# A change to a kernel

A Trainium2 kernel in Tile for eight cores. Each change is traced through the code before it is run; then its result is given, and at the end why.

## The inputs

From the reference program:

~~~python
D_MODEL = 1024
BATCH = 1
SEQ = 256
DEPTH = 2
SGU_CHUNK = 128
SGU_GROUPS = 4
SGU_WIDTH = 512
SGU_GROUP_W = SGU_WIDTH // SGU_GROUPS
SSM_WIDTH = 512
SSM_GROUP = 16
SSM_GROUPS = SSM_WIDTH // SSM_GROUP
SSM_STATE = 64
DT_MIN = 0.001
DT_MAX = 0.1
ATT_HEADS = 8
HEAD_DIM = 64
ATT_WIDTH = ATT_HEADS * HEAD_DIM
MOBA_BLOCK = 256
MOBA_TOPK = 3
Q_CHUNK = 128
N_BRANCH = 3
IN_COLS = 2 * SGU_WIDTH + SSM_WIDTH + 3 * ATT_WIDTH + N_BRANCH * D_MODEL
D_FF = -(-8 * D_MODEL // (3 * 256)) * 256
DN_ALPHA = (2 * DEPTH) ** 0.25
DN_BETA = (8 * DEPTH) ** -0.25
LN_EPS = 1e-5
NEG_INF = -1e30
kernel_name = "gated_hybrid_gmlp_s5_moba_deepnorm"
~~~

The reference program's inputs, by name, type and shape, before any split over the cores:

~~~text
x: bfloat16 [1, 256, 1024]
w_in: bfloat16 [2, 1024, 6144]
sgu_ln_g: bfloat16 [2, 512]
sgu_ln_b: bfloat16 [2, 512]
sgu_w: bfloat16 [2, 4, 128, 128]
sgu_b: bfloat16 [2, 4, 128]
ssm_lambda_re: bfloat16 [2, 32, 64]
ssm_lambda_im: bfloat16 [2, 32, 64]
ssm_log_dt: bfloat16 [2, 32]
ssm_b_re: bfloat16 [2, 32, 64, 16]
ssm_b_im: bfloat16 [2, 32, 64, 16]
ssm_c_re: bfloat16 [2, 32, 16, 64]
ssm_c_im: bfloat16 [2, 32, 16, 64]
ssm_d: bfloat16 [2, 512]
glu_w: bfloat16 [2, 512, 512]
glu_b: bfloat16 [2, 512]
w_branch_a: bfloat16 [2, 512, 1024]
w_branch_b: bfloat16 [2, 512, 1024]
w_branch_c: bfloat16 [2, 512, 1024]
w_out: bfloat16 [2, 1024, 1024]
ln1_g: bfloat16 [2, 1024]
ln1_b: bfloat16 [2, 1024]
ffn_w1: bfloat16 [2, 1024, 2816]
ffn_w3: bfloat16 [2, 1024, 2816]
ffn_w2: bfloat16 [2, 2816, 1024]
ln2_g: bfloat16 [2, 1024]
ln2_b: bfloat16 [2, 1024]
~~~

## The kernel

This version passes the check below. Parts that the changes do not touch are left out, as marked.

~~~python
import numpy as np
import ml_dtypes
from concourse import bass, mybir
BF = mybir.dt.bfloat16
F = mybir.dt.float32
ALU = mybir.AluOpType
AF = mybir.ActivationFunctionType
X = mybir.AxisListType.X
ALL = ("core_a", "core_b", "hbm")
ALPHA = 4.0 ** 0.25
EPS = 1e-5
MAGIC = 12582912.0
TWO_PI = 6.2831845
HID = (118, 117, 117)
# ... lines 15 to 23 left out
def _consts():
# ... lines 25 to 33 left out
    mult = np.concatenate([np.arange(5), 4.0 * np.arange(64)]).astype(np.float32)
    mult = np.broadcast_to(mult, (128, 69))
    cb = np.concatenate([ident, tril_t, 2 * ident, mult], 1).astype(ml_dtypes.bfloat16)
    return cb, al.astype(ml_dtypes.bfloat16)
def kernel(tc, ins, outs):
    nc = tc.nc
    out = outs[0]
    V, S, T, G, D = nc.vector, nc.scalar, nc.tensor, nc.gpsimd, nc.sync
    cb_np, al_np = _consts()
    cb_d, al_d = nc.inline_tensor(cb_np, name="cb_d"), nc.inline_tensor(al_np, name="al_d")
    pid = D.partition_id()
    with tc.sbuf_pool(name="sb", bufs=1) as P, tc.psum_pool(name="ps", bufs=1) as PP:
        cnt = [0]
        loc = [None]
        def sb(shape, dt=F, name="t", pool=None):
            cnt[0] += 1
            if pool is None and loc[0] is not None:
                loc[0] += 1
                return P.tile(shape, dt, name=f"{name}_{cnt[0]}", tag=f"loc{loc[0]}", bufs=1)
            return (pool or P).tile(shape, dt, name=f"{name}_{cnt[0]}")
# ... lines 54 to 61 left out
        def psf(shape):
            cnt[0] += 1
            return view(PP.tile([128, 512], F, name=f"pf_{cnt[0]}", tag="pf", bufs=5), shape)
# ... lines 65 to 67 left out
        def dma(eng, out, in_, slow=False):
            eng.dma_start(out=out, in_=in_, **({"allow_slow_non_contiguous": True} if slow else {}))
        W = [dict() for _ in range(2)]
# ... lines 71 to 76 left out
        def pieces(l, nm):
# ... lines 78 to 86 left out
            elif nm == "glu":
                yield t[:], ins["glu_w"][l].rearrange("(p s) n -> p s n", s=4)
            elif nm in ("wa", "wb", "wc"):
                yield t[:], ins["w_branch_" + nm[1]][l].rearrange("(p s) n -> p s n", s=4)
            elif nm == "out":
                yield t[:], ins["w_out"][l].rearrange("(p s) n -> p s n", s=8)
            elif nm in ("ffn_w1", "ffn_w3"):
                src = ins[nm][l].rearrange("(k p) n -> p k n", p=128)
                for k in (0, 4):
                    yield t[:, k:k + 4, :], src[:, k:k + 4, :]
            else:
                rows = ins["ffn_w2"][l].rearrange("(R m) n -> R (m n)", m=352)
# ... lines 99 to 101 left out
                yield t[117:118, :, 0, :], rows[:, 351 * 128:352 * 128].unsqueeze(0)
        def load(l, *names, dep=None):
            for nm in names:
                for dst, src in pieces(l, nm):
                    if dep is not None and dst.shape[0] > 1:
                        G.tensor_copy(dst[0:1, 0, 0:1], dep)
                    D.dma_start(out=dst, in_=src)
# ... lines 109 to 131 stand in the diff
        D.dma_start(out=sgw[:], in_=ins["sgu_w"].rearrange("l o t s -> t (l o) s"))
        sgb = sb([1, 2, 128], BF, "sgb")
        D.dma_start(out=sgb[:], in_=ins["sgu_b"].rearrange("l o t -> o l t"))
        sgn = sb([128, 2, 2, 64], BF, "sgn")
# ... lines 136 to 144 stand in the diff
        gown = sb([128, 2, 2], BF, "gown")
        lnw = sb([128, 3, 2, 128], BF, "lnw")
        for v, pre in enumerate(("ln1", "ln2")):
            dma(D, gown[:, v, :], ins[f"{pre}_g"][:, bass.ds(pid * 128, 128)].rearrange("l c -> c l"), True)
            for i, sfx in enumerate("gb"):
                o = (v * 2 + i) * 16
                D.dma_start(out=lnr[o:o + 16, :], in_=ins[f"{pre}_{sfx}"].rearrange("l (k p) -> (l k) p", p=128))
        fgb = W[0]["ffn_w1"][:].rearrange("p k n -> p (k n)")[:, 0:2048].rearrange("p (i n) -> p i n", i=2)
# ... lines 153 to 156 left out
        scr = sb([1, 1], F, "scr")
        S.activation(scr[:], ones[0:1, 0:1], AF.Exp)
        ones_f = sb([128, 128], F, "ones_f")
        G.memset(ones_f[:], 1.0)
        mhalf = sb([128, 2])
        G.memset(mhalf[:], -0.5)
        AB = sb([128, 4, 4, 2, 32], BF, "AB")
        QA = sb([128, 4, 5, 2, 32], BF, "QA")
        G.memset(AB[:], 0.0)
# ... lines 166 to 173 left out
        def warm(n, src=None):
            src = wtile[:] if src is None else src
            for _ in range(n):
                T.matmul(wps[:, 0:256], lhsT=wtile[0:src.shape[0], 0:128], rhs=src, start=True, stop=True)
# ... lines 178 to 184 left out
        def xcopy(h, k4, eng):
            (eng.copy if eng is S else eng.tensor_copy)(xT[:, k4 * 4:k4 * 4 + 4, h * 128:(h + 1) * 128], xpt[h, k4])
        dt, gb, ri = sb([128, 4]), sb([64, 2]), sb([128, 2, 4])
        x1, x2, x3 = sb([128, 4]), sb([128, 4]), sb([128, 4])
# ... lines 189 to 194 left out
        def prep_c():
# ... lines 196 to 204 left out
        def prep_common():
            bc5 = lambda a: a.unsqueeze(2).to_broadcast([128, 4, 5])
            m5 = mult[:, 0:5].unsqueeze(1).to_broadcast([128, 4, 5])
            S.activation(dt[:], ldb[:], AF.Exp)
            G.tensor_tensor(x3[:], lrb[:], dt[:], ALU.mult)
            G.tensor_tensor(rarg[:], bc5(x3[:]), m5, ALU.mult)
            S.activation(rn[:], rarg[:], AF.Exp)
            den, w1 = sb([128, 4]), sb([128, 4])
            L1, L2 = sb([128, 2, 4]), sb([128, 2, 4])
            V.tensor_tensor(den[:], lrb[:], lrb[:], ALU.mult)
            V.tensor_tensor(w1[:], lib[:], lib[:], ALU.mult)
            V.tensor_tensor(den[:], den[:], w1[:], ALU.add)
# ... lines 217 to 219 left out
            V.tensor_tensor(L2[:, 0], lib[:], den[:], ALU.mult)
            V.tensor_copy(L2[:, 1], L1[:, 0])
            V.scalar_tensor_tensor(x1[:], lib[:], 1.0 / (2 * np.pi), dt[:], ALU.mult, ALU.mult)
            V.tensor_scalar(x2[:], x1[:], MAGIC, MAGIC, ALU.add, ALU.subtract)
            V.tensor_tensor(x1[:], x1[:], x2[:], ALU.subtract)
            V.tensor_tensor(angs[:, 0], bc5(x1[:]), m5, ALU.mult)
            V.tensor_scalar(angs[:, 1], angs[:, 0], 0.25, None, ALU.add)
# ... lines 227 to 233 stand in the diff
            V.tensor_scalar(tr[:], ang[:], MAGIC, MAGIC, ALU.add, ALU.subtract)
            m, q, q2 = sb([128, 4]), sb([128, 2, 4]), sb([128, 2, 4])
            bc2 = lambda a: a.unsqueeze(1).to_broadcast([128, 2, 4])
            V.tensor_tensor(A[:, 0], rn[:], trs[:, 1], ALU.mult)
            V.tensor_tensor(A[:, 1], rn[:], trs[:, 0], ALU.mult)
            G.tensor_scalar(A[:, 2], A[:, 1], -1.0, None, ALU.mult)
            V.tensor_scalar(m[:], A[:, 0, :, 1], -1.0, None, ALU.add)
            V.tensor_tensor(q2[:], L2[:], bc2(A[:, 1, :, 1]), ALU.mult)
            V.tensor_tensor(q[:], L1[:], bc2(m[:]), ALU.mult)
            V.tensor_tensor(q[:], q[:], q2[:], ALU.add)
            u1, u2 = sb([128, 2, 4, 4]), sb([128, 2, 4, 4])
            qb = q[:].unsqueeze(3).to_broadcast([128, 2, 4, 4])
            for u, c in ((u1, 0), (u2, 1)):
                V.tensor_tensor(u[:], A[:, c, :, 0:4].unsqueeze(1).to_broadcast([128, 2, 4, 4]), qb, ALU.mult)
            V.tensor_tensor(wn[:, 0], u1[:, 0], u2[:, 1], ALU.subtract)
            V.tensor_tensor(wn[:, 1], u1[:, 1], u2[:, 0], ALU.add)
        def prep_tables():
            V.tensor_tensor(ang[:], ang[:], tr[:], ALU.subtract)
            S.activation(tr[:], ang[:], AF.Sin, scale=TWO_PI)
            G.tensor_copy(rt[:, :, :, 1:64], rn[:, :, 4:5].unsqueeze(2).to_broadcast([128, 4, 2, 63]))
        def cmul(E, xr, xi, yn, N, dst, conj_neg, l):
# ... lines 255 to 265 left out
        def prep_ab(E, l):
            cmul(E, Bt[0], Bt[1], wn, 4, AB, False, l)
        def prep_qa(E, l):
            cmul(E, Cc[:, 0], Cc[:, 1], A, 5, QA, True, l)
        def prep_pt(l):
            pt = psb([64, 8, 128])
            for n in range(4):
                for c in range(2):
                    for j in range(2):
                        T.transpose(pt[32 * j:32 * j + 32, 2 * n + c, :], AB[:, 2 * l + j, n, c, :], ident)
            (S.copy if l else V.tensor_copy)(PT[l][:], pt)
        def prep_kt(l):
            kp = psf([64, 4, 32])
            for j in range(2):
                for n in range(4):
                    for c in range(2):
                        T.matmul(kp[32 * j:32 * j + 32, n, :], lhsT=AB[:, 2 * l + j, n, c, :], rhs=QA[:, 2 * l + j, 0, c, :],
                                 start=c == 0, stop=c == 1)
            for j in range(2):
                b = slice(32 * j, 32 * j + 32)
                S.copy(KT[l][b, 1:4, b], kp[b, 1:4, :])
                V.scalar_tensor_tensor(KT[l][b, 0, b], ident[b, b], dcol[b, l:l + 1], kp[b, 0, :], ALU.mult, ALU.add)
        WT = []
        def prep_sgu():
            for l in range(2):
                pt = psb([128, 128])
                T.transpose(pt, sgw[:, l, :], ident)
                wt = sb([128, 128], BF, "sguT", pool=P)
                V.tensor_tensor(wt[:], pt, tril, ALU.mult)
                WT.append(wt)
        gb2 = sb([128, 2, 2, 8, 2], BF, "gb2")
        ghalf = sb([128, 2, 2])
        def prep_ln():
            pt = psb([128, 2, 2, 16])
            T.transpose(pt.rearrange("p a b c -> p (a b c)"), lnr[:], ident[0:64, 0:64])
# ... lines 301 to 307 stand in the diff
            n = t.shape[2]
            p = psf([2, n])
            for k in range(8):
                T.matmul(p, lhsT=gb2[:, v, l, k, :], rhs=t[:, k, :], start=k == 0, stop=k == 7)
            r = sb([2, n], BF, "cs", pool=P)
            S.copy(r[:], p)
            CS[lw, nm] = r
        E = []
        for l in range(2):
            e = {}
            if l:
                e = {nm: E[0][nm] for nm in ("h0", "h1", "h2", "mg", "x1", "y", "ba", "bb", "bc")}
            for nm in ("st_s", "st_1", "st_2"):
                e[nm] = sb([128, 8, 4], F, nm)
            for nm in ("y", "ba", "bb", "bc")[4 * l:]:
                e[nm] = sb([128, 4, 256], BF, "x" + nm)
            for nm in ("x2", "mg", "x1")[:3 - 2 * l]:
                e[nm] = sb([128, 8, 256], BF, "x" + nm)
            for i in range(3 * (1 - l)):
                e[f"h{i}"] = sb([HID[i], 8, 256], BF, f"h{i}")
            E.append(e)
        shared = list({id(t): t[:] for e in E for t in e.values()}.values())
        with tc.collective(replica_groups=[list(range(8))], shared_outs=shared, sems=26) as cc:
            sems = list(cc.sems)
            def send(dst, src, pat):
                s = sems.pop()
                kw = {"sizes": {"q": 16}} if "(q s)" in pat else {}
                inc = cc.remote_dma_broadcast_einops(dst, src, remote_sem=s, repeat=pat, **kw)
                return lambda: cc.wait_inc(s, inc, acquire=[dst])
            FULL, SPLIT = "R p f -> S p R f", "R (q s) f -> S (R q) s f"
# ... lines 338 to 346 left out
            def ln_diag(ex, rs, var):
# ... lines 348 to 350 left out
                S.activation(dg[:, 1], ident, AF.Copy, scale=rs[:, 1:2])
# ... lines 352 to 354 left out
            def ln_rows(ms, sd, dg):
                pbc = psf([128, 256])
                for h in range(2):
                    T.matmul(pbc[:, 128 * h:128 * h + 128], lhsT=ones_f[:], rhs=dg[:, h], start=True, stop=True)
                pr = psb([2, 2, 128])
                for h in range(2):
                    T.transpose(pr[:, h, :], ms[:, h, :], ident)
                rbc, rows = sb([128, 256], F, "rbc"), sb([2, 256], BF, "rows")
                S.copy(rbc[:], pbc)
                V.tensor_copy(rows[:], pr.rearrange("p a b -> p (a b)"))
                return rows, rbc
            def own_xn(tok, ex, rs):
                xn = sb([128, 2, 128], F, "xn")
                for h in range(2):
                    V.tensor_scalar(xn[:, h], tok[:, h], ex[:, h:h + 1], rs[:, h:h + 1], ALU.subtract, ALU.mult)
                return xn
# ... lines 371 to 387 stand in the diff
                rk = sb([128, 2, 128], BF, "rk")
                S.copy(rk[:], tok)
                return wx, ws, rk
            lnwa = sb([128, 3, 2, 128], BF, "lnwa")
            st = {}
            class Layer:
# ... lines 394 to 402 stand in the diff
                    if self.fold:
                        T.matmul(p, lhsT=CS[self.l, nm][:], rhs=st["rows"][:], start=False, stop=True)
                def sa_mm(self):
                    psa = self.psa = psf([128, 2, 128])
                    for h in range(2):
                        for k in range(8):
                            T.matmul(psa[:, h, :], lhsT=st["xT"][:, k, h * 128:(h + 1) * 128], rhs=self.w["sa"][:, k, :],
                                     start=k == 0 and (h == 0 or not self.fold), stop=k == 7 and not self.fold)
                    if self.fold:
                        for h in range(2):
                            T.matmul(psa[:, h, :], lhsT=st["rows"][:, h * 128:(h + 1) * 128], rhs=CS[self.l, "sa"][:],
                                     start=False, stop=h == 1)
                def z_evac(self):
                    zT = sb([64, 256], BF, "zT")
                    if self.fold:
                        V.tensor_tensor(zT[:], self.pzu[0:64, :], st["rbc"][0:64, :], ALU.mult)
                    else:
                        S.copy(zT[:], self.pzu[0:64, :])
                    self.zT, self.zv = zT, zT[:].rearrange("p (k t) -> p t k", t=4)
                def qk_evac(self):
                    qT, kT = self.qT, self.kT = sb([64, 256], BF, "qT"), sb([64, 256], BF, "kT")
                    if self.fold:
                        rbc = st["rbc"]
                        V.scalar_tensor_tensor(qT[:], self.pqk[0:64, :], 0.125, rbc[0:64, :], ALU.mult, ALU.mult)
                        V.tensor_tensor(kT[:], self.pqk[64:128, :], rbc[64:128, :], ALU.mult)
                    else:
                        S.activation(qT[:], self.pqk[0:64, :], AF.Copy, scale=0.125)
                        S.copy(kT[:], self.pqk[64:128, :])
                def u_evac(self):
                    uT = self.uT = sb([64, 256], F, "uT")
                    src = self.pzu[64:128, :]
                    if self.fold:
                        V.tensor_tensor(uT[:], src, st["rbc"][64:128, :], ALU.mult)
                        src = uT[:]
                    self.u_src = src
                def u_gelu(self):
                    S.activation(self.uT[:], self.u_src, AF.Gelu_apprx_tanh)
                def sv_gelu(self):
                    vg, sq, s4 = sb([128, 2, 64]), sb([128, 64], BF), sb([128, 4])
# ... lines 442 to 448 left out
                def v_evac(self):
                    vat = self.vat = sb([128, 2, 64], BF, "vat")
                    for h in range(2):
                        S.activation(vat[:, h], self.psa[:, h, 64:128], AF.Copy, scale=st["rs"][:, h:h + 1] if self.fold else 1.0)
                def ssm_in(self):
                    self.Sp = [psf([128, 2, 64]) for _ in range(2)]
                    for j in range(2):
                        b = slice(32 * j, 32 * j + 32)
                        for c in range(2):
                            for t in range(4):
                                T.matmul(self.Sp[j][:, c, :], lhsT=PT[self.l][b, (3 - t) * 2 + c, :], rhs=self.zv[b, t, :],
                                         start=t == 0, stop=t == 3)
                def ssm_mod(self):
# ... lines 462 to 471 left out
                def ssm_scan(self):
# ... lines 473 to 480 left out
                    V.tensor_tensor(H[:, :, 1], ma[:, :, 1], mb[:, :, 0], ALU.add)
                    self.H = H
                def y_intra(self):
                    yp = self.yp = psf([64, 4, 64])
                    for t2 in range(4):
                        for t in range(t2 + 1):
                            T.matmul(yp[:, t2, :], lhsT=KT[self.l][:, t2 - t, :], rhs=self.zv[:, t, :],
                                     start=t2 == 0 and t == 0, stop=False)
                def y_inter(self):
                    for c in range(2):
                        for t2 in range(4):
                            for j in range(2):
                                T.matmul(self.yp[32 * j:32 * j + 32, t2, 1:64], lhsT=QA[:, 2 * self.l + j, t2 + 1, c, :],
                                         rhs=self.H[:, j, c, 0:63], start=False, stop=t2 == 3 and c == 1)
                def y_out(self):
                    yT = self.yT = sb([64, 256], BF, "yT")
                    S.activation(yT[:].rearrange("p (k t) -> p t k", t=4), self.yp, AF.Gelu_apprx_tanh)
                    self.w_y = send(self.e["y"][:], yT[:], SPLIT)
                def glu(self):
                    self.w_y()
# ... lines 501 to 506 stand in the diff
                    self.wb = send(self.e["bb"][:], bbT[:], SPLIT)
# ... lines 508 to 521 stand in the diff
                        T.matmul(pm[:, h, :], lhsT=ones[0:1, :], rhs=sgb[:, l, :], start=False, stop=True)
                    V.tensor_tensor(baT[:], self.uT[:], pm.rearrange("p a b -> p (a b)"), ALU.mult)
                    self.wa = send(self.e["ba"][:], baT[:], SPLIT)
                def scores(self):
                    sc = self.sc = psf([128, 384])
                    for lo, n, h in ((0, 128, 0), (128, 256, 1)):
                        T.matmul(sc[:, lo:lo + n], lhsT=ident, rhs=al[:, lo:lo + n], start=True, stop=False)
                        T.matmul(sc[:, lo:lo + n], lhsT=self.qT[:, h * 128:(h + 1) * 128], rhs=self.kT[:, 0:n], start=False, stop=True)
                def amax(self):
                    nm = self.nm = sb([128, 2])
                    V.tensor_reduce(nm[:, 0:1], self.sc[:, 0:128], X, ALU.max, negate=True)
                    V.tensor_reduce(nm[:, 1:2], self.sc[:, 128:384], X, ALU.max, negate=True)
                def aexp(self):
                    pe, rsum = self.pe, self.rsum = sb([128, 384], BF, "pe"), sb([128, 2])
                    for h, sl in ((0, slice(0, 128)), (1, slice(128, 384))):
                        S.activation(pe[:, sl], self.sc[:, sl], AF.Exp, bias=self.nm[:, h:h + 1], accum_out=rsum[:, h:h + 1])
                def anorm(self):
                    rinv, pe = sb([128, 2]), self.pe
                    V.reciprocal(rinv[:], self.rsum[:])
                    for h, sl in ((0, slice(0, 128)), (1, slice(128, 384))):
                        V.tensor_scalar(pe[:, sl], pe[:, sl], rinv[:, h:h + 1], None, ALU.mult)
                def atrans(self):
# ... lines 544 to 551 stand in the diff
                    T.matmul(po[:, 1, :], lhsT=vat[:, 0, :], rhs=pT[:, 1, :], start=True, stop=False)
                    T.matmul(po[:, 1, :], lhsT=vat[:, 1, :], rhs=pT[:, 2, :], start=False, stop=True)
                    bcT = sb([64, 256], BF, "bcT")
                    S.copy(bcT[:], po.rearrange("p a b -> p (a b)"))
                    self.wc = send(self.e["bc"][:], bcT[:], SPLIT)
                def gate_mm(self, nm):
                    n = "g%d" % "abc".index(nm)
                    self.gp[nm] = self.proj(n)
                    self.corr(n, self.gp[nm])
                def gate_act(self, nm):
                    g = self.g[nm] = sb([128, 256], F, "gt")
                    if self.fold:
                        V.tensor_tensor(g[:], self.gp[nm], st["rbc"][:], ALU.mult)
                        S.activation(g[:], g[:], AF.Tanh, scale=0.5)
                    else:
                        S.activation(g[:], self.gp[nm], AF.Tanh, scale=0.5)
                    if nm == "b":
                        G.tensor_scalar(g[:], g[:], 0.5, 0.5, ALU.mult, ALU.add)
                def branch(self, nm):
                    getattr(self, "w" + nm)()
                    p = psf([128, 256])
                    for s in range(4):
                        T.matmul(p, lhsT=self.w["w" + nm][:, s, :], rhs=self.e["b" + nm][:, s, :], start=s == 0, stop=s == 3)
                    m = sb([128, 256], F, "m" + nm)
                    if nm == "b":
                        V.tensor_tensor(m[:], self.g[nm][:], p, ALU.mult)
                    else:
                        V.scalar_tensor_tensor(m[:], self.g[nm][:], 1.0, p, ALU.add, ALU.mult)
                    return m
                def w_out(self):
                    psT = psf([128, 256])
# ... lines 583 to 798 stand in the diff
                e = L.e
                for i in range(3):
                    L.wh[i]()
                    for h in range(2):
                        for k in range(8):
                            T.matmul(pf2[h], lhsT=e[f"h{i}"][:, k, h * 128:(h + 1) * 128], rhs=W[1]["w2"][0:HID[i], k, i, :],
                                     start=i == 0 and k == 0, stop=i == 2 and k == 7)
                r, s4, sq = sb([128, 2, 128], BF, "rl"), sb([128, 4]), sb([128, 128])
                for h in range(2):
                    V.scalar_tensor_tensor(r[:, h], pf2[h], rh[:, h:h + 1], L.x1r[:, h], ALU.mult, ALU.add, accum_out=s4[:, h:h + 1])
                    S.activation(sq[:], r[:, h], AF.Square, accum_out=s4[:, 2 + h:3 + h])
                w_s = send(e["st_2"][:], s4[:], FULL)
                w_x = send(e["x2"][:], r[:].rearrange("p a b -> p (a b)"), FULL)
                w_s()
                ex, rs, _ = moments(e["st_2"][:], 1024)
# ... lines 814 to 816 left out
                dst = [xs[:, h, :] for h in range(2)]
                src = [e["x2"][:, :, h * 128:(h + 1) * 128] for h in range(2)]
# ... lines 819 to 825 left out
~~~

## The check

Each version is built for the chip and then run in the instruction-level simulator with its race detector on. The run must end, and the outputs must be finite and agree with the reference within bounds. A version can fail by a data race, a semaphore race, a deadlock, NaN or inf, wrong values, a read of memory that it has not written, or a refusal by the build. The simulator fills memory that was never written with NaN and refuses most reads of bytes that still belong to an earlier tile. Tile gives a tile its slot at its first write; tiles of one tag take their slots in the order in which the code first writes them, while other ready work may be reordered; a deadlock over slots is found when the kernel is built.

## Change 1, to the kernel above

~~~diff
--- before.py
+++ after.py
@@ -109,23 +109,22 @@
         cb = sb([128, 453], BF, "cb")
         ident, tril, ident2, mult = cb[:, 0:128], cb[:, 128:256], cb[:, 256:384], cb[:, 384:453]
         xs = sb([128, 2, 1024], BF, "xs")
-        D.dma_start(out=xs[:, 0, :], in_=ins["x"][0, 0:128, :])
-        D.dma_start(out=cb[:], in_=cb_d[:, :])
-        D.dma_start(out=xs[:, 1, :], in_=ins["x"][0, 128:256, :])
         lrb, lib, ldb = (sb([128, 4], BF, n) for n in ("lr", "li", "ld"))
         for g in range(2):
             src = ins["ssm_log_dt"].rearrange("l (j g) -> g (l j)", g=2)[g:g + 1, :]
             dma(S, ldb[64 * g:64 * g + 64, :], src.to_broadcast([64, 4]), True)
         dma(D, lib[:], ins["ssm_lambda_im"].rearrange("l (j g) p -> (g p) (l j)", g=2), True)
         dma(D, lrb[:], ins["ssm_lambda_re"].rearrange("l (j g) p -> (g p) (l j)", g=2), True)
-        load(0, "zu", "sa")
+        D.dma_start(out=cb[:], in_=cb_d[:, :])
+        D.dma_start(out=xs[:, 0, :], in_=ins["x"][0, 0:128, :])
         Bt = [sb([128, 4, 16], BF, "Bt") for _ in range(2)]
+        Cn = sb([64, 2, 2, 64], BF, "Cn")
         for c, nm in enumerate(("ssm_b_re", "ssm_b_im")):
             D.dma_start(out=Bt[c][:], in_=ins[nm].rearrange("l (j g) p h -> (g p) (l j) h", g=2))
-        Cn = sb([64, 2, 2, 64], BF, "Cn")
         for c, nm in enumerate(("ssm_c_re", "ssm_c_im")):
-            D.dma_start(out=Cn[:, :, c, :], in_=ins[nm].rearrange("l g h p -> (g h) l p"))
-        load(0, "qk")
+            dma(S, Cn[:, :, c, :], ins[nm].rearrange("l g h p -> (g h) l p"))
+        D.dma_start(out=xs[:, 1, :], in_=ins["x"][0, 128:256, :])
+        load(0, "zu", "sa", "qk")
         al = sb([128, 384], BF, "al")
         D.dma_start(out=al[:], in_=al_d[bass.ds(pid, 1), :, :].rearrange("o p n -> (o p) n"))
         sgw = sb([128, 2, 128], BF, "sgw")
@@ -136,9 +135,9 @@
         for i, nm in enumerate(("sgu_ln_g", "sgu_ln_b")):
             D.dma_start(out=sgn[:, i, :, :], in_=ins[nm].rearrange("l c -> (l c)").unsqueeze(0).to_broadcast([128, 128]).rearrange("p (l c) -> p l c", l=2))
         dcol, gbcol = sb([64, 2], BF, "dcol"), sb([64, 2], BF, "gbcol")
-        dma(D, dcol[:], ins["ssm_d"].rearrange("l c -> c l"), True)
-        dma(D, gbcol[:], ins["glu_b"].rearrange("l c -> c l"), True)
-        load(0, "g0", "g2", "g1", "glu", "wc", "wa", "wb", "out")
+        dma(S, dcol[:], ins["ssm_d"].rearrange("l c -> c l"), True)
+        dma(S, gbcol[:], ins["glu_b"].rearrange("l c -> c l"), True)
+        load(0, "glu", "g0", "g2", "wa", "wc", "g1", "wb", "out")
         xo = sb([128, 2, 128], BF, "xo")
         D.dma_start(out=xo[:], in_=ins["x"][0, :, bass.ds(pid * 128, 128)].rearrange("(h p) n -> p h n", p=128))
         lnr = sb([64, 128], BF, "lnr")
@@ -227,7 +226,8 @@
             V.tensor_scalar(trs[:], angs[:], MAGIC, MAGIC, ALU.add, ALU.subtract)
             V.tensor_tensor(angs[:], angs[:], trs[:], ALU.subtract)
             S.activation(trs[:], angs[:], AF.Sin, scale=TWO_PI)
-            xcopy(1, 1, V)
+            xcopy(0, 0, V)
+            xcopy(0, 1, V)
             mb = mult[:, 5:69].unsqueeze(1).to_broadcast([128, 4, 64])
             V.tensor_tensor(ang[:, 0], x1[:].unsqueeze(2).to_broadcast([128, 4, 64]), mb, ALU.mult)
             V.tensor_scalar(ang[:, 1], ang[:, 0], 0.25, None, ALU.add)
@@ -301,7 +301,7 @@
             dst = gb2[:].rearrange("p v l k i -> p v (l k) i")
             S.activation(dst[:, :, :, 0], pt[:, :, 0, :], AF.Copy, scale=-1.0)
             S.copy(dst[:, :, :, 1], pt[:, :, 1, :])
-            G.tensor_copy(ghalf[:], gown[:])
+            G.tensor_scalar(ghalf[:], gown[:], 0.5, None, ALU.mult)
         CS = {}
         def colsums(l, v, lw, nm):
             t = W[lw][nm]
@@ -371,17 +371,22 @@
             def own_x(xn, n):
                 for i, op in ((0, ALU.mult), (1, ALU.add)):
                     G.tensor_tensor(xn[:], xn[:], lnwa[:, n, i].unsqueeze(1).to_broadcast([128, 2, 128]), op)
-            def tail(rT, v, wn_x, wn_st, l):
-                rg, sq, st = sb([128, 256], BF, "rg"), sb([128, 256], BF, "rsq"), sb([128, 4])
-                V.tensor_scalar(rg[:], rT[:], ghalf[:, v, l:l + 1], None, ALU.mult)
+            def tail(psT, rbc, v, wn_x, wn_st, l):
+                rT, rg, sq, s4 = sb([128, 256], BF, "rT"), sb([128, 256], BF, "rg"), sb([128, 256], BF, "rsq"), sb([128, 4])
+                if rbc is None:
+                    V.tensor_scalar(rg[:], psT, ghalf[:, v, l:l + 1], None, ALU.mult)
+                    S.activation(rT[:], psT, AF.Copy, scale=0.5)
+                else:
+                    V.scalar_tensor_tensor(rg[:], psT, ghalf[:, v, l:l + 1], rbc[:], ALU.mult, ALU.mult)
+                    V.scalar_tensor_tensor(rT[:], psT, 0.5, rbc[:], ALU.mult, ALU.mult)
+                wx = send(E[l][wn_x][:], rg[:], FULL)
                 V.tensor_tensor(sq[:], rT[:], rT[:], ALU.mult)
-                wx = send(E[l][wn_x][:], rg[:], FULL)
                 ps = psf([128, 4])
                 for i in range(4):
                     T.matmul(ps[:, i:i + 1], lhsT=(rT, sq)[i // 2][:, (i % 2) * 128:(i % 2) * 128 + 128], rhs=ones[:, 0:1],
                              start=True, stop=True)
-                V.tensor_copy(st[:], ps)
-                ws = send(E[l][wn_st][:], st[:], FULL)
+                V.tensor_copy(s4[:], ps)
+                ws = send(E[l][wn_st][:], s4[:], FULL)
                 tok = psb([128, 2, 128])
                 for h in range(2):
                     T.transpose(tok[:, h, :], rT[:, h * 128:(h + 1) * 128], ident)
@@ -394,9 +399,9 @@
                 def __init__(self, l):
                     self.l, self.w, self.e, self.fold = l, W[l], E[l], l > 0
                     self.g, self.gp = {}, {}
-                def proj(self, nm):
-                    p = psf([128, 256])
-                    for k in range(8):
+                def proj(self, nm, p=None, ks=range(8)):
+                    p = psf([128, 256]) if p is None else p
+                    for k in ks:
                         T.matmul(p, lhsT=self.w[nm][:, k, :], rhs=st["xT"][:, k, :], start=k == 0, stop=k == 7 and not self.fold)
                     return p
                 def corr(self, nm, p):
@@ -501,6 +506,9 @@
                     pgl = psf([64, 256])
                     for s in range(4):
                         T.matmul(pgl, lhsT=self.w["glu"][:, s, :], rhs=self.e["y"][:, s, :], start=s == 0, stop=s == 3)
+                    self.pgl = pgl
+                def glu_act(self):
+                    pgl = self.pgl
                     tg, bbT = sb([64, 256], F, "tg"), sb([64, 256], BF, "bbT")
                     S.activation(tg[:], pgl, AF.Tanh, bias=gb[:, self.l:self.l + 1], scale=0.5)
                     V.scalar_tensor_tensor(bbT[:], tg[:], 1.0, self.yT[:], ALU.add, ALU.mult)
@@ -508,14 +516,18 @@
                 def sgu_mom(self):
                     self.w_st()
                     self.smom = moments(self.e["st_s"][:], 512)
-                def sgu_mix(self):
+                def sgu_norm(self):
                     l = self.l
                     ex, rs, _ = self.smom
-                    vn, vb, baT = sb([128, 2, 64]), sb([128, 2, 64], BF, "vb"), sb([64, 256], BF, "baT")
+                    vn, vb = sb([128, 2, 64]), sb([128, 2, 64], BF, "vb")
                     for h in range(2):
                         V.tensor_scalar(vn[:, h, :], self.vg[:, h, :], ex[:, h:h + 1], rs[:, h:h + 1], ALU.subtract, ALU.mult)
                     V.tensor_tensor(vn[:], vn[:], sgn[:, 0, l].unsqueeze(1).to_broadcast([128, 2, 64]), ALU.mult)
                     V.tensor_tensor(vb[:], vn[:], sgn[:, 1, l].unsqueeze(1).to_broadcast([128, 2, 64]), ALU.add)
+                    self.vb = vb
+                def sgu_mix(self):
+                    l, vb = self.l, self.vb
+                    baT = sb([64, 256], BF, "baT")
                     pm = psf([64, 2, 128])
                     for h in range(2):
                         T.matmul(pm[:, h, :], lhsT=vb[:, h, :], rhs=WT[l][:], start=True, stop=False)
@@ -544,8 +556,10 @@
                     ptp = psb([128, 3, 128])
                     for i in range(3):
                         T.transpose(ptp[:, i, :], self.pe[:, i * 128:(i + 1) * 128], ident)
+                    self.ptp = ptp
+                def ptcopy(self):
                     self.pT = sb([128, 3, 128], BF, "pT")
-                    V.tensor_copy(self.pT[:], ptp)
+                    V.tensor_copy(self.pT[:], self.ptp)
                 def aval(self):
                     po, pT, vat = psf([64, 2, 128]), self.pT, self.vat
                     T.matmul(po[:, 0, :], lhsT=vat[:, 0, :], rhs=pT[:, 0, :], start=True, stop=True)
@@ -583,216 +597,234 @@
                     for h in range(2):
                         T.matmul(psT[:, h * 128:(h + 1) * 128], lhsT=st["xres"][:, h, :], rhs=ident2, start=h == 0, stop=False)
                     self.w_mg()
-                    if self.fold:
-                        load(1, "w2", dep=self.e["mg"][0:1, 7, 0:1])
                     for k in range(8):
                         T.matmul(psT, lhsT=self.w["out"][:, k, :], rhs=self.e["mg"][:, k, :], start=False, stop=k == 7)
-                    r1 = sb([128, 256], BF, "r1")
-                    V.tensor_scalar(r1[:], psT, 0.5, None, ALU.mult)
-                    self.w_x1, self.w_s1, self.rk1 = tail(r1, 0, "x1", "st_1", self.l)
-                def merge(self, filler):
+                    self.w_x1, self.w_s1, self.rk1 = tail(psT, None, 0, "x1", "st_1", self.l)
+                def merge_ac(self):
                     m_a = self.branch("a")
-                    m_c = self.branch("c")
-                    V.tensor_tensor(m_c[:], m_c[:], m_a[:], ALU.add)
-                    filler()
+                    self.m_c = self.branch("c")
+                    V.tensor_tensor(self.m_c[:], self.m_c[:], m_a[:], ALU.add)
+                def merge_b(self):
                     m_b = self.branch("b")
                     mg = sb([128, 256], BF, "mg")
-                    V.tensor_tensor(mg[:], m_c[:], m_b[:], ALU.add)
+                    V.tensor_tensor(mg[:], self.m_c[:], m_b[:], ALU.add)
                     self.w_mg = send(self.e["mg"][:], mg[:], SPLIT)
                 def ffn_mm(self, nm, i):
                     p = psf([HID[i], 256])
                     for k in range(8):
                         T.matmul(p, lhsT=self.w[nm][:, k, i:352:3], rhs=self.e["x1"][:, k, :], start=k == 0, stop=False)
                     return p
-                def ffn_corr(self, i, p1, p3):
-                    for nm, p in (("ffn_w1", p1), ("ffn_w3", p3)):
-                        T.matmul(p, lhsT=CS[self.l, nm][:, i:352:3], rhs=self.rows1[:], start=False, stop=True)
-                def ffn_act(self, i, p1, p3):
+                def ffn_corr(self, nm, i, p):
+                    T.matmul(p, lhsT=CS[self.l, nm][:, i:352:3], rhs=self.rows1[:], start=False, stop=True)
+                def ffn_c(self, i, p1):
                     m = HID[i]
-                    a1, t, c, hh = sb([m, 256], F, "fa"), sb([m, 256], BF, "ft"), sb([m, 256], F, "fc"), sb([m, 256], BF, "fh")
+                    a1, t, c = sb([m, 256], F, "fa"), sb([m, 256], BF, "ft"), sb([m, 256], F, "fc")
                     V.tensor_tensor(a1[:], p1, self.rbc1[0:m, :], ALU.mult)
                     S.activation(t[:], a1[:], AF.Tanh, scale=0.5)
+                    return a1, t, c
+                def ffn_c2(self, atc):
+                    a1, t, c = atc
                     V.scalar_tensor_tensor(c[:], t[:], 1.0, a1[:], ALU.add, ALU.mult)
+                    return c
+                def ffn_h(self, i, c, p3):
+                    hh = sb([HID[i], 256], BF, "fh")
                     V.tensor_tensor(hh[:], c[:], p3, ALU.mult)
                     self.wh.append(send(self.e[f"h{i}"][:], hh[:], FULL))
-                def ffn_up(self):
+                def ffn_up(self, loads):
                     self.wh = []
+                    w1, w3 = "ffn_w1", "ffn_w3"
                     self.w_x1()
-                    p10 = self.ffn_mm("ffn_w1", 0)
+                    p10 = self.ffn_mm(w1, 0)
                     self.w_s1()
                     self.st1 = moments(self.e["st_1"][:], 1024)
-                    if not self.fold:
-                        load(1, "zu", "sa", "qk", dep=self.e["x1"][0:1, 7, 0:1])
+                    loads()
                     ms, self.sd1, dg = ln_diag(*self.st1)
-                    p30 = self.ffn_mm("ffn_w3", 0)
+                    p30 = self.ffn_mm(w3, 0)
                     self.rows1, self.rbc1 = ln_rows(ms, self.sd1, dg)
-                    p11 = self.ffn_mm("ffn_w1", 1)
-                    self.ffn_corr(0, p10, p30)
-                    self.ffn_act(0, p10, p30)
+                    p11 = self.ffn_mm(w1, 1)
+                    self.ffn_corr(w1, 0, p10)
+                    self.ffn_corr(w3, 0, p30)
+                    self.ffn_corr(w1, 1, p11)
+                    x0 = self.ffn_c(0, p10)
+                    x1 = self.ffn_c(1, p11)
+                    c0 = self.ffn_c2(x0)
+                    self.ffn_h(0, c0, p30)
+                    c1 = self.ffn_c2(x1)
+                    p31 = self.ffn_mm(w3, 1)
+                    self.ffn_corr(w3, 1, p31)
+                    p12 = self.ffn_mm(w1, 2)
+                    self.ffn_corr(w1, 2, p12)
+                    self.ffn_h(1, c1, p31)
+                    x2 = self.ffn_c(2, p12)
+                    c2 = self.ffn_c2(x2)
+                    p32 = self.ffn_mm(w3, 2)
+                    self.ffn_corr(w3, 2, p32)
+                    self.ffn_h(2, c2, p32)
                     xn = own_xn(self.rk1, *self.st1[0:2])
-                    p31 = self.ffn_mm("ffn_w3", 1)
-                    self.ffn_corr(1, p11, p31)
-                    self.ffn_act(1, p11, p31)
                     own_x(xn, self.l)
                     self.x1r = xn
-                    p12 = self.ffn_mm("ffn_w1", 2)
-                    p32 = self.ffn_mm("ffn_w3", 2)
-                    self.ffn_corr(2, p12, p32)
-                    self.ffn_act(2, p12, p32)
             with tc.manual_schedule():
                 loc[0] = None
                 L = Layer(0)
                 xres = sb([128, 2, 128], BF, "xres")
                 st["xT"], st["xres"] = xT, xres
-                warm(20)
+                warm(16)
                 xtrans(0, 0)
                 xtrans(0, 1)
-                xcopy(0, 0, V)
-                xcopy(0, 1, V)
+                prep_common()
+                prep_c()
                 xtrans(1, 0)
+                xcopy(1, 0, S)
                 xtrans(1, 1)
-                xcopy(1, 0, S)
-                prep_common()
+                xcopy(1, 1, S)
+                prep_ab(V, 0)
+                prep_qa(G, 0)
                 loc[0] = 0
                 L.pzu = L.proj("zu")
-                prep_ab(V, 0)
                 L.z_evac()
                 L.u_evac()
+                prep_pt(0)
+                prep_tables()
                 L.sa_mm()
-                prep_c()
-                prep_qa(G, 0)
+                L.ssm_in()
                 L.pqk = L.proj("qk")
-                prep_tables()
-                prep_pt(0)
+                L.qk_evac()
+                L.ssm_mod()
                 L.sv_gelu()
+                load(0, "ffn_w1", dep=L.s4[0:1, 0:1])
+                prep_kt(0)
                 L.u_gelu()
-                L.v_evac()
-                L.qk_evac()
-                L.ssm_in()
                 L.scores()
-                L.ssm_mod()
-                L.amax()
                 L.ssm_scan()
-                prep_sgu()
-                L.aexp()
-                L.gate_mm("a")
-                prep_kt(0)
                 L.y_intra()
                 L.y_inter()
                 L.y_out()
+                L.v_evac()
+                L.amax()
+                L.aexp()
+                prep_sgu()
+                L.sgu_mom()
+                L.gate_mm("a")
+                G.tensor_scalar(gb[:], gbcol[:], 0.5, None, ALU.mult)
+                L.glu()
+                L.glu_act()
+                load(0, "ffn_w3", dep=L.e["y"][0:1, 3, 0:1])
                 L.anorm()
-                L.sgu_mom()
                 L.atrans()
+                L.sgu_norm()
                 L.sgu_mix()
+                L.ptcopy()
                 L.aval()
                 L.gate_act("a")
                 L.gate_mm("c")
                 L.gate_act("c")
                 L.gate_mm("b")
                 L.gate_act("b")
-                G.tensor_scalar(gb[:], gbcol[:], 0.5, None, ALU.mult)
-                L.glu()
-                load(0, "ffn_w1", dep=L.yT[0:1, 0:1])
                 G.tensor_scalar(xres[:], xo[:], ALPHA, None, ALU.mult)
+                L.merge_ac()
+                L.merge_b()
                 prep_ln()
-                load(0, "ffn_w3", dep=L.e["y"][0:1, 3, 0:1])
-                def fill():
-                    colsums(0, 0, 0, "ffn_w1")
-                L.merge(fill)
-                load(0, "w2", dep=L.e["bb"][0:1, 3, 0:1])
+                colsums(0, 0, 0, "ffn_w1")
                 prep_ab(V, 1)
-                colsums(0, 0, 0, "ffn_w3")
                 L.w_out()
                 for n, (pre, l) in enumerate((("ln1", 0), ("ln1", 1), ("ln2", 0))):
                     for i, sfx in enumerate("gb"):
                         D.dma_start(out=lnw[:, n, i, :], in_=ins[f"{pre}_{sfx}"][l:l + 1, bass.ds(pid * 128, 128)].to_broadcast([128, 128]))
                 prep_qa(V, 1)
-                warm(8)
+                colsums(0, 0, 0, "ffn_w3")
                 prep_pt(1)
-                prep_kt(1)
+                warm(4)
+                def loads():
+                    load(0, "w2", dep=L.e["x1"][0:1, 7, 0:1])
+                    load(1, "zu", "sa", dep=L.e["x1"][0:1, 7, 0:1])
                 V.tensor_scalar(lnwa[:].rearrange("p a b c -> p (a b c)"), lnw[:].rearrange("p a b c -> p (a b c)"), ALPHA, None, ALU.mult)
-                L.ffn_up()
+                L.ffn_up(loads)
                 xsd = sb([128, 2, 128], BF, "xsd")
                 for h in range(2):
                     V.tensor_scalar(xsd[:, h], L.x1r[:, h], L.sd1[:, h:h + 1], None, ALU.mult)
+                prep_kt(1)
                 psT = psf([128, 256])
-                for h in range(2):
-                    T.matmul(psT[:, h * 128:(h + 1) * 128], lhsT=xsd[:, h, :], rhs=ident2, start=h == 0, stop=False)
                 for i in range(3):
                     L.wh[i]()
                     for k in range(8):
                         T.matmul(psT, lhsT=W[0]["w2"][0:HID[i], k, i, :], rhs=L.e[f"h{i}"][:, k, :],
-                                 start=False, stop=i == 2 and k == 7)
-                load(1, "g0", dep=L.e["h2"][0:1, 7, 0:1])
-                r2 = sb([128, 256], BF, "r2")
-                V.scalar_tensor_tensor(r2[:], psT, 0.5, L.rbc1[:], ALU.mult, ALU.mult)
-                w_x2, w_s2, rk2 = tail(r2, 1, "x2", "st_2", 0)
-                for nm in ("zu", "qk", "sa"):
+                                 start=i == 0 and k == 0, stop=i == 2 and k == 7)
+                    if i == 0:
+                        for h in range(2):
+                            T.matmul(psT[:, h * 128:(h + 1) * 128], lhsT=xsd[:, h, :], rhs=ident2, start=False, stop=False)
+                load(1, "qk", dep=L.e["h2"][0:1, 7, 0:1])
+                w_x2, w_s2, rk2 = tail(psT, L.rbc1, 1, "x2", "st_2", 0)
+                for nm in ("zu", "sa", "qk"):
                     colsums(0, 1, 1, nm)
-                warm(4)
+                warm(2)
                 e0 = L.e
                 loc[0] = None
                 w_x2()
                 w_s2()
-                load(1, "glu", "wc", "wa", "wb", "g2", dep=e0["x2"][0:1, 7, 0:1])
-                for i, sfx in enumerate("gb"):
-                    D.dma_start(out=fgb[:, i, :], in_=ins[f"ln2_{sfx}"][1:2, :].to_broadcast([128, 1024]))
+                load(1, "glu", "g0", "g2", "wa", "wc", "g1", "wb", "out", dep=e0["x2"][0:1, 7, 0:1])
                 L = Layer(1)
                 st["xT"] = e0["x2"]
                 L.pzu = L.proj("zu")
                 st_in = moments(e0["st_2"][:], 1024)
                 st["rs"] = st_in[1]
                 ms, sd, dg = ln_diag(*st_in)
-                L.pqk = L.proj("qk")
                 st["rows"], st["rbc"] = ln_rows(ms, sd, dg)
-                x2n = own_xn(rk2, *st_in[0:2])
                 loc[0] = 0
                 L.corr("zu", L.pzu)
                 L.z_evac()
+                L.pqk = L.proj("qk", None, range(0, 4))
+                L.ssm_in()
+                L.proj("qk", L.pqk, range(4, 8))
                 L.corr("qk", L.pqk)
                 L.qk_evac()
+                L.ssm_mod()
                 L.sa_mm()
-                L.u_evac()
-                L.ssm_in()
                 L.scores()
                 L.sv_gelu()
-                load(1, "g1", "out", dep=L.s4[0:1, 0:1])
+                load(1, "ffn_w1", "ffn_w3", dep=L.s4[0:1, 0:1])
+                L.amax()
+                L.ssm_scan()
+                L.aexp()
+                colsums(0, 1, 1, "g0")
+                L.gate_mm("a")
+                colsums(0, 1, 1, "g2")
+                L.y_intra()
+                L.y_inter()
+                L.y_out()
+                L.u_evac()
+                L.sgu_mom()
+                L.u_gelu()
+                L.v_evac()
+                L.anorm()
+                L.gate_act("a")
+                L.atrans()
+                L.sgu_norm()
+                L.ptcopy()
+                L.gate_mm("c")
+                L.aval()
+                L.sgu_mix()
+                L.glu()
+                L.glu_act()
+                L.gate_act("c")
+                colsums(0, 1, 1, "g1")
+                L.gate_mm("b")
+                L.gate_act("b")
+                x2n = own_xn(rk2, *st_in[0:2])
                 own_x(x2n, 2)
                 st["xres"] = xres2 = sb([128, 2, 128], BF, "xres", pool=P)
                 G.tensor_copy(xres2[:], x2n[:])
-                L.u_gelu()
-                L.v_evac()
-                L.ssm_mod()
-                L.amax()
-                L.aexp()
-                L.ssm_scan()
-                colsums(0, 1, 1, "g0")
-                L.gate_mm("a")
-                L.y_intra()
-                L.y_inter()
-                L.y_out()
-                L.anorm()
-                L.sgu_mom()
-                L.atrans()
-                colsums(0, 1, 1, "g2")
-                L.sgu_mix()
-                L.aval()
-                L.gate_act("a")
-                L.gate_mm("c")
-                L.gate_act("c")
-                L.glu()
-                load(1, "ffn_w1", dep=L.e["y"][0:1, 3, 0:1])
-                colsums(0, 1, 1, "g1")
-                L.gate_mm("b")
-                L.gate_act("b")
-                def fill():
-                    colsums(1, 0, 1, "ffn_w1")
-                L.merge(fill)
-                load(1, "ffn_w3", dep=L.e["bb"][0:1, 3, 0:1])
+                L.merge_ac()
+                L.merge_b()
+                colsums(1, 0, 1, "ffn_w1")
+                warm(2)
                 L.w_out()
+                colsums(1, 0, 1, "ffn_w3")
                 warm(4)
-                colsums(1, 0, 1, "ffn_w3")
-                L.ffn_up()
+                def loads():
+                    load(1, "w2", dep=L.e["x1"][0:1, 7, 0:1])
+                    for i, sfx in enumerate("gb"):
+                        D.dma_start(out=fgb[:, i, :], in_=ins[f"ln2_{sfx}"][1:2, :].to_broadcast([128, 1024]))
+                L.ffn_up(loads)
                 rh = sb([128, 2], F, "rh")
                 V.tensor_scalar(rh[:], L.st1[1][:], 0.5, None, ALU.mult)
                 pf2 = [psf([128, 128]), psf([128, 128])]
~~~

### Trace

**1. Hunks in order.**
- Loads: `cb`, `xs`, `Cn` reordered; `Cn`, `dcol`, `gbcol` move to the ACT queue; weight order changes.
- `prep_common`: `xcopy(1,1,V)` becomes `xcopy(0,0,V)`, `xcopy(0,1,V)`.
- `ghalf` becomes 0.5*`gown`.
- `tail` takes `psT` and `rbc`; `rT` is made inside.
- `proj` takes `p` and `ks`; `glu`, `sgu_mix` and `atrans` are split.
- `merge` is split; `ffn_*` regrouped; loads become a callback.
- Schedule: both layers reordered; `own_xn(rk2)` and `u_evac` of layer 1 move late; `fgb` DMA and `w2` loads move into `loads()`.

**2. Loads.** Does each reader still follow a writer? `Cn` is allocated before its loop. The ACT-issued copies have the same access patterns as the SP ones, and both queues are hardware descriptor queues without a cast, so legality does not change. `dma(S, Cn...)` passes no slow flag, and neither did the SP form. `load(0, "zu", "sa", "qk")` precedes `L.proj("zu")`; `glu` to `out` are loaded before the schedule starts. All are tracked tile writes.

**3. x transposes.** `xtrans(0,0)`, `xtrans(0,1)` fill two bf16 PSUM tiles. `prep_common` copies both out, then `prep_c` runs, then `xtrans(1,0)`, `xcopy(1,0,S)`, `xtrans(1,1)`, `xcopy(1,1,S)`. At most two `xpt` tiles are live, as in the old order, and all four parts of `xT` are written before `L.proj("zu")`. The body of `prep_c` is left out.

**4. The factor 0.5.** Is it applied once? Old: `r1 = 0.5*psT`, `rg = r1*gown`. New: `rg = psT*ghalf` with `ghalf = 0.5*gown`, and `rT = 0.5*psT`. With `rbc`: `(psT*ghalf)*rbc` and `(psT*0.5)*rbc`, equal to old `r2*gown` and `r2`. Both calls of `tail` are converted. `ghalf` is written in `prep_ln()`, before layer 0's `w_out()`. Each vector instruction has one PSUM tensor input. In the `rbc is None` arm VectorE and ScalarE read the same bank of `psT`; the Trainium skill's PSUM page says that such a pair collides even read against read, but Tile serializes two engines on one bank of a tensor. The arithmetic holds.

**5. Semaphores.** Per layer the sends are `st_s`, `y`, `ba`, `bb`, `bc`, `mg`, `x1`, `st_1`, `h0..h2`, `x2`, `st_2`: 13, so 26 for two layers, equal to `sems=26`. The `st_s` send stands in left-out lines, but `self.w_st()` names it. All cores pop in the same order. Every `w_*` closure is still called before its reader: `w_y` in `glu`, `w_st` in `sgu_mom`, `wa`/`wc` in `merge_ac`, `wb` in `merge_b`, `wh` in the loop.

**6. Shared buffers reused in layer 1.** Can a peer overwrite `y`, `x1` or `h2` while this core's GpSimd dep copy still reads it?
- `load(0,"ffn_w3", dep=y)`: copy, then DMA over the same element, then w3 matmul, then `h`, then `x2`. A peer sends layer 1's `y` only after its `x2` wait.
- `load(0,"w2", dep=x1)`: feeds `psT`, hence `x2`.
- `load(1,"zu","sa", dep=x1)`: feeds layer 1's branches; a peer sends the next `x1` only after `mg` from all.
- `load(1,"qk", dep=h2)`: feeds layer 1's `mg` and `x1`; the next `h2` comes after those.

Each read is ordered by data through an exchange. `x2` has its own tile per layer.

**7. PSUM slots `pf`, five.** Layer 0: `pzu` is live until `u_gelu` (unfolded `u_src` is PSUM), plus `psa`, `Sp` twice, `pqk`: five, exactly full. `qk_evac` frees one before `prep_kt(0)` takes `kp`. Even if `Sp` lived until the scan, that is `pzu`, `psa`, `Sp`, `Sp`, `kp` = 5; `u_gelu` then frees `pzu` before `scores`.

FFN: `p10`, `p30`, `pbc` = 3, then `p10`, `p30`, `p11` = 3; later `p31`, `p12` = 2.

Layer 1: `pzu` now lives to the late `u_evac`. `pzu`, `pqk`, `Sp`, `Sp` = 4; after `qk_evac`, with `Sp` kept pessimistically, `psa` and `sc` make 5. After `aexp` and the scan: `pzu`, `psa`, plus a colsum; then gate `a`, a colsum = 4; then `yp` = 4. The limit is never passed.

**8. Split accumulation.** `L.proj("qk", None, range(0,4))` starts at k=0; `ssm_in` writes two other tiles, hence other banks; `range(4,8)` runs with `start` false, and k=7 has `stop` false under fold; `corr` closes. A start clears bits only in its own bank, so the partial sum survives. In the FFN, `psT` starts at i=0,k=0 over all 256 columns and the `xsd` halves add afterwards, so no half is overwritten.

**9. Loc tags.** `rk2` is allocated in layer 0 under a `loc` tag and now read after the reset to 0. Does a layer 1 tile need that slot first? In layer 0 `rk2` comes after the attention tiles, gates, the four merge tiles, the first `tail`, the FFN tiles, `xsd` and four `tail` tiles. Layer 1 at `own_xn(rk2)` has gone only through `gate_act("b")`, before its merge tiles; up to there both layers allocate the same method tiles in different order. Its index is far below `rk2`'s, so the slot is demanded only after the read. All other layer 0 local tiles are read last before `loc[0] = 0`. No cycle forms.

**10. `fgb` in `W[0]["ffn_w1"]`.** The DMA now follows `load(1,"ffn_w1","ffn_w3")`. Would it overwrite live weights? `sb` gives each tile a name of its own while `loc[0]` is None, and `W[0]` and `W[1]` are filled by separate calls there, so they are separate. Layer 0's last read of `ffn_w1` is in its own FFN.

**11. New names and readers.** `self.pgl`, `self.vb`, `self.ptp`, `self.m_c` are set before use in both layers. `L.s4` exists after `sv_gelu`. `gb` is written before `glu_act`. `CS` for `g0`, `g2`, `g1` and both `ffn` weights exists before each `corr`. `prep_tables` precedes `ssm_mod`, `prep_pt` precedes `ssm_in`, `prep_kt` precedes `y_intra`. `ffn_corr` closes each of the six groups before its reader; `lnwa` is ready before `own_x`.

**12. Space.** `prep_c`, `prep_ab(V,0)`, `prep_qa(G,0)` now run with `loc[0] = None`, so any temporaries there no longer overlap with layer 1. The body of `cmul` is left out and the total cannot be formed.

**13. Weighing.** No printed line leads to a fault. The riskiest new access is the late read of `rk2`, closed by its high tag index; next is the exactly full `pf` pool in layer 0, closed by `L.qk_evac()` before `prep_kt(0)`. What remains is space in unseen lines. The forecast is that this version passes.

Verdict before the run: it passes the check (chance of passing: 83 in 100).

### Result

The version passed the check.

## Why change 1 passed

A near version read memory that it had not written, or went out of bounds:

~~~text
concourse.bass_interp.WorkerFailure: Worker process crashed during simulation: 1 (exit code 1), 2 (exit code 1), 3 (exit code 1), 4 (exit code 1), 5 (exit code 1), 6 (exit code 1), 7 (exit code 1), 8 (exit code 1)
Worker 1 raised RuntimeError: Attempt to read data for sbuf tensor lnwa_102_259 (id: 106) accessed memory that's uninitialized
(The other workers' errors are in this exception's `raised`, and on stderr.)
~~~

From that version to this one:

~~~diff
--- before.py
+++ after.py
@@ -738,6 +738,6 @@
                     load(0, "w2", dep=L.e["x1"][0:1, 7, 0:1])
                     load(1, "zu", "sa", dep=L.e["x1"][0:1, 7, 0:1])
+                V.tensor_scalar(lnwa[:].rearrange("p a b c -> p (a b c)"), lnw[:].rearrange("p a b c -> p (a b c)"), ALPHA, None, ALU.mult)
                 L.ffn_up(loads)
-                V.tensor_scalar(lnwa[:].rearrange("p a b c -> p (a b c)"), lnw[:].rearrange("p a b c -> p (a b c)"), ALPHA, None, ALU.mult)
                 xsd = sb([128, 2, 128], BF, "xsd")
                 for h in range(2):
~~~

One place where this regrouping can break is the scaled layer-norm table. Inside the FFN, `own_x(xn, self.l)` multiplies and adds `lnwa[:, n, i]` on GpSimd, and it runs within `L.ffn_up(loads)`. The only write of `lnwa` in the printed code is `V.tensor_scalar(lnwa[:]..., lnw[:]..., ALPHA, ...)`.

In this version that line stands just before `L.ffn_up(loads)`. It covers the whole tile, and it follows the loop that fills all three `n` and both `i` entries of `lnw` by DMA. So the read of `lnwa` in layer 0's FFN has a traced writer, and Tile orders the two.

The near version differs only in placing the same line after `L.ffn_up(loads)`. There the first `own_x` is traced before any write of `lnwa`. Tile derives a dependency on earlier accesses, so no wait could be made for a later writer, and all eight workers crashed; the one error printed, worker 1's, says that a read of `lnwa_102_259` "accessed memory that's uninitialized". The rule comes from the message together with the order of the code: the writer must be written before the reader. The second call, `own_x(x2n, 2)`, comes later in either version.

The trace in hindsight. The forecast was right. Step 11 decided it, with "`lnwa` is ready before `own_x`", but it quoted no line for this, and step 13 ranked other accesses as riskier. Step 7's count for layer 1 holds: after `aexp` and the scan, `pzu`, `psa` and the colsum for `g0` are 3, and `pzu`, `psa`, the gate tile and the colsum for `g2` are then 4. Steps 3, 5, 7, 9 and 12 rested partly on left-out lines: `prep_c`, the `st_s` send, `ssm_mod` and `ssm_scan`, local tags, and the space total. The pass settles those slot and space doubts for the build; nothing about the chip follows.

To carry over. When a schedule is regrouped into methods, find for each tile read but not filled inside a called method the line that fills it, and check that it stands before the call, as with `lnwa` before `L.ffn_up(loads)`.
